# A change to a kernel

A Trainium2 kernel in Tile for eight cores. Each change is traced through the code before it is run; then its result is given, and at the end why.

## The inputs

From the reference program:

~~~python
D_MODEL = 2048
BATCH = 1
SEQ = 256
DEPTH = 2
N_MEM = 256
NUM_MIXERS = 2
N_A = (DEPTH + 1) // 2
N_B = DEPTH // 2
MIX_WIDTH = (3 * D_MODEL) // 4
XA_HEADS = 4
XA_WIDTH = D_MODEL - MIX_WIDTH
XA_DIM = XA_WIDTH // XA_HEADS
HGRN_HEAD_DIM = 128
HGRN_HEADS = MIX_WIDTH // HGRN_HEAD_DIM
GLA_HEADS = 4
GLA_KEY_WIDTH = MIX_WIDTH // 2
GLA_DK = GLA_KEY_WIDTH // GLA_HEADS
GLA_DV = MIX_WIDTH // GLA_HEADS
GLA_GATE_RANK = 16
GLA_GATE_NORMALIZER = 16.0
CHUNK = 64
D_FF = ((8 * D_MODEL // 3 + 255) // 256) * 256
EPS = 1e-6
HGRN_IN = 4 * MIX_WIDTH + XA_WIDTH
GLA_IN = 2 * GLA_KEY_WIDTH + 2 * MIX_WIDTH + GLA_GATE_RANK + XA_WIDTH
kernel_name = "hgrn2_gla_interleaved_memxattn_trunk"
_drawn_inputs = setup_float32
def setup_float32(seed: int = 0) -> dict:
    key = jax.random.key(0)
    ks = jax.random.split(key, 20)
    f32 = jnp.float32
    def nrm(k, shape, scale):
        return jax.random.normal(k, shape, f32) * scale
    def gain(k, shape):
        return 1.0 + 0.02 * jax.random.normal(k, shape, f32)
    return {
        "x": jax.random.normal(ks[0], (BATCH, SEQ, D_MODEL), f32),
        "mem": jax.random.normal(ks[1], (BATCH, N_MEM, D_MODEL), f32),
        "norm_mix": gain(ks[2], (DEPTH, D_MODEL)),
        "norm_ffn": gain(ks[3], (DEPTH, D_MODEL)),
        "norm_mem": gain(ks[4], (D_MODEL,)),
        "norm_final": gain(ks[5], (D_MODEL,)),
        "hgrn_w_in": nrm(ks[6], (N_A, D_MODEL, HGRN_IN), D_MODEL ** -0.5),
        "hgrn_lb_logits": nrm(ks[7], (N_A, MIX_WIDTH), 0.5),
        "hgrn_onorm": gain(ks[8], (N_A, HGRN_HEAD_DIM)),
        "gla_w_in": nrm(ks[9], (N_B, D_MODEL, GLA_IN), D_MODEL ** -0.5),
        "gla_w_gk": nrm(ks[10], (N_B, GLA_GATE_RANK, GLA_KEY_WIDTH), GLA_GATE_RANK ** -0.5),
        "gla_b_gk": nrm(ks[11], (N_B, GLA_KEY_WIDTH), 0.01),
        "gla_onorm": gain(ks[12], (N_B, GLA_DV)),
        "w_mem_kv": nrm(ks[13], (DEPTH, D_MODEL, 2 * XA_WIDTH), D_MODEL ** -0.5),
        "w_out": nrm(ks[14], (DEPTH, D_MODEL, D_MODEL), D_MODEL ** -0.5),
        "w_gate_up": nrm(ks[15], (DEPTH, D_MODEL, 2 * D_FF), D_MODEL ** -0.5),
        "w_down": nrm(ks[16], (DEPTH, D_FF, D_MODEL), D_FF ** -0.5),
    }
def setup_float32(seed=0):
    import zlib
    import numpy as np
    out = dict(_drawn_inputs(seed))
    spreads = {}
    factors = {'norm_ffn': 2.727,
     'norm_mem': 8.0,
     'norm_final': 7.528,
     'hgrn_onorm': 4.132,
     'gla_b_gk': 25.355,
     'gla_onorm': 40.937}
    for name, (base, spread) in spreads.items():
        noise = np.random.default_rng([zlib.crc32(name.encode()), seed]).standard_normal(out[name].shape)
        drawn = base * np.exp(spread * noise) if base else spread * noise
        out[name] = __import__('jax').numpy.asarray(drawn.astype(out[name].dtype))
    for name, factor in factors.items():
        out[name] = (out[name] * factor).astype(out[name].dtype)
    return out
def setup_inputs():
    return {k: jnp.asarray(v).astype(jnp.bfloat16) for k, v in setup_float32(0).items()}
~~~

## The kernel

This version passes the check below. Parts that the changes do not touch are left out, as marked.

~~~python
import concourse.bass as bass
from concourse import mybir
from concourse.masks import make_identity
BF = mybir.dt.bfloat16
F32 = mybir.dt.float32
ALU = mybir.AluOpType
AF = mybir.ActivationFunctionType
AX = mybir.AxisListType.X
D = 2048
T = 128
KT = 16
MIXW = 1536
FF = 704
EPS = 1e-6
ALL = [list(range(8))]
PIECE = 1024
HOP = 140
class Op:
    def __init__(self, eng, name, fn, args, kw):
        self.eng, self.fn, self.args, self.kw, self.ready = eng, fn, args, kw, None
        if "out" in kw:
            outs, rest = [kw["out"]], list(args)
# ... lines 23 to 25 left out
        for k, v in kw.items():
            if k == "accum_out":
                outs.append(v)
            elif k != "out" and hasattr(v, "tensor"):
                src.append(v)
        self.outs, self.src = [span(a) for a in outs], [span(a) for a in src]
# ... lines 32 to 34 left out
        if eng == "PE":
            self.cols = n * (2 if name == "matmul" and kw["rhs"].dtype == F32 else 1)
            self.cost = max(32, self.cols) * 0.515
            if any(h == 1 << 30 for _, _, h in self.src):
                self.cost = max(self.cost, 106)
        elif eng == "DVE":
            self.cost = (130 if name == "scalar_tensor_tensor" else 62) + n * (0.53 if name in ("tensor_scalar_max",) else 2.0 if name == "tensor_tensor_scan" else 1.06)
        elif eng == "ACT":
            fixed = [187 if hasattr(kw.get("bias"), "tensor") else 0, 144 if hasattr(kw.get("scale"), "tensor") else 0,
                     94 if name == "activation" else 51]
# ... lines 45 to 47 left out
def span(a):
    name, sz = a.tensor.name, 4 if a.dtype == F32 else 2
    if not isinstance(a.offset, int):
        return name, 0, 1 << 30
    lo = a.offset % a.ap[0][0] if a.ap[0][0] else a.offset
    return name, lo * sz, (lo + sum(st * (n - 1) for st, n in a.ap[1:]) + 1) * sz
class Token:
    count = 0
    def __init__(self):
        Token.count += 1
        self.tensor, self.name = self, f"token{Token.count}"
class Eng:
    def __init__(self, obj, eng):
        self.obj, self.eng = obj, eng
    def __getattr__(self, name):
        fn = getattr(self.obj, name)
        return lambda *a, **k: Op(self.eng, name, fn, a, k)
class Alloc:
    def __init__(self, tag, shape, name, dt=F32, reserve=0):
        self.tag, self.shape, self.name, self.dt, self.reserve = tag, shape, name, dt, reserve
class Sched:
    def __init__(self, psum):
        self.psum, self.live, self.freed = psum, {t: 0 for t in psum}, {t: [0] for t in psum}
        self.tag, self.free_at, self.wr, self.rd, self.ev, self.th, self.n = {}, {}, {}, {}, {}, [], 0
        self.free_at["DMA"], self.now = 1000, 0
        self.depth = 1060 * 1024
        self.cols, self.sent, self.wait = {}, {}, {}
    def load(self, o, n, small):
        t0 = max(self.free_at["DMA"], self.now + 1300)
        t = t0 + n / 333 * (2 if small else 1)
        self.free_at["DMA"] = t
        nm, lo, hi = span(o)
        self.wr.setdefault(nm, []).append((lo, hi, t + 900, "DMA"))
    def fire(self, name):
        self.ev[name] = self.now
    def spawn(self, prio, gen):
        self.n += 1
        th = {"p": prio, "n": self.n, "g": gen, "t": self.now, "x": None}
        self.step(th, None, True)
    def release(self, ap):
        nm = ap.tensor.name
        tag = self.tag.pop(nm)
        self.live[tag] -= 1
        self.freed[tag].append(max([r[2] for r in self.rd.get(nm, [])] + [r[2] for r in self.wr.get(nm, [])] + [0]))
    def step(self, th, val, first=False):
        try:
            x = next(th["g"]) if first else th["g"].send(val)
        except StopIteration:
            if not first:
                self.th.remove(th)
            return
        th["x"] = x
        if first:
            self.th.append(th)
    def ready(self, op, t):
        for nm, lo, hi in op.src:
            for a, b, e, g in self.wr.get(nm, ()):
                if a < hi and lo < b:
                    t = max(t, e + (HOP if g != op.eng else 0))
        for nm, lo, hi in op.outs:
            for rec in (self.wr, self.rd):
                for a, b, e, g in rec.get(nm, ()):
                    if a < hi and lo < b and g != op.eng:
                        t = max(t, e + HOP)
        return t
    def issue(self, th, op, t):
        self.now = t
        if op.eng == "PE":
            w = int(t // 3413)
            gap, o = t - self.free_at.get("PE", 0), op.args[0]
            if gap > 1000 and hasattr(op, "spare"):
                for i in range(int((gap - 300) * 0.6 / 66)):
                    self.warm(op.spare, False)
                    self.cols[w] = self.cols.get(w, 0) + 128
            elif gap > 1000 and op.kw.get("start") and o.dtype == F32 and len(o.shape) == 2 and o.shape[-1] >= 128:
                for i in range(int((gap - 300) * 0.6 / 66)):
                    self.warm(o[:, 0:128], True)
                    for j in range(3):
                        self.cols[w - j] = self.cols.get(w - j, 0) + (128 if (w - j) * 3413 < t - i * 110 < (w - j + 1) * 3413 else 0)
# ... lines 127 to 131 left out
        for rec, lst in ((self.rd, op.src), (self.wr, op.outs)):
            for nm, lo, hi in lst:
                old = rec.setdefault(nm, [])
                old[:] = [r for r in old if not (lo <= r[0] and r[1] <= hi)][-40:]
                old.append((lo, hi, e, op.eng))
        if op.eng == "POOL" and hasattr(op, "send"):
            nm, lo, hi = op.send
            i = self.sent[nm] = self.sent.get(nm, -1) + 1
            d = t + 60 + self.wait.get(nm.split("_")[0] + str(i), 1000)
            self.free_at["DMA"] = max(self.free_at["DMA"], d) + op.dur
            for rec in self.wr.values():
                rec[:] = [r[:2] + (r[2] + op.dur, "DMA") if r[3] == "DMA" and r[2] > d + 900 else r for r in rec]
            self.wr[nm] = [(0, 1 << 30, d + op.dur + 430 - HOP, "RDMA")]
        r = op.fn(*op.args, **op.kw)
        th["t"] = t
        self.step(th, r)
    def run(self):
        while self.th:
            cand = []
            for th in self.th:
                x = th["x"]
                if isinstance(x, str):
                    if x in self.ev:
                        cand.append((max(th["t"], self.ev[x]), th, None))
                elif isinstance(x, Alloc):
                    if self.live[x.tag] + x.reserve < self.psum[x.tag][1]:
                        cand.append((th["t"], th, None))
# ... lines 159 to 162 left out
            assert cand, [(t["x"] if isinstance(t["x"], str) else vars(t["x"]).get("name", "?")) for t in self.th]
            t, th, eng = min(cand, key=lambda c: (c[2] is not None, c[0], c[1]["p"]))
            x = th["x"]
            if isinstance(x, str):
                th["t"] = t
                self.now = max(t, self.now) if False else t
                self.step(th, None)
            elif isinstance(x, Alloc):
                pool, k = self.psum[x.tag]
                ap = pool.tile(x.shape, x.dt, name=x.name, tag=x.tag) if pool else Token()
# ... lines 173 to 178 left out
            else:
                best, slack = (t, th), 40 + (x.cost / 2 if eng != "PE" else 0)
                for c in cand:
                    if c[2] == eng and c[0] <= t + slack and c[1]["p"] < best[1]["p"]:
                        best = (c[0], c[1])
                t, th = best
# ... lines 185 to 190 left out
def input_shard_spec():
    return {}
def kernel(tc, ins, outs):
    nc = tc.nc
# ... lines 195 to 204 left out
    with ExitStack() as es:
        cst = es.enter_context(tc.tile_pool(name="cst", bufs=1))
        wp = es.enter_context(tc.tile_pool(name="wp", bufs=1))
        rp = es.enter_context(tc.tile_pool(name="rp", bufs=1))
        ap_ = es.enter_context(tc.tile_pool(name="act", bufs=1))
        pmm = es.enter_context(tc.tile_pool(name="pmm", bufs=5, space=bass.MemoryType.PSUM))
        psm = es.enter_context(tc.tile_pool(name="psm", bufs=3, space=bass.MemoryType.PSUM))
        wdmas = []
        def wdma(o, i):
# ... lines 214 to 220 left out
            for d, z in reversed(wdmas):
                tot += z
                if tot > S.depth and d is not ins_:
                    tc.add_manual_dep(ins_.ins, d.ins.name,
                                      mybir.DependencyInfo(mybir.DependencyClass.Sync, mybir.DependencyReason.DATA),
                                      reason="bounded prefetch queue")
                    break
            return ins_
        def act_t(shape, dt, tag, bufs=1):
            return ap_.tile(shape, dt, name=tag, tag=tag, bufs=bufs)
        WAIT = {'Q00': 1123, 'X10': 2694, 'X00': 443, 'P00': 533, 'Q01': 799, 'P10': 2549, 'Q10': 370, 'P01': 1700, 'Q02': 1300, 'X01': 1300, 'X11': 2300, 'KVB0': 1200, 'Q11': 1800, 'P02': 750, 'Q03': 600, 'P11': 700, 'Q12': 370, 'P03': 370, 'Q04': 370, 'X02': 868, 'X12': 540, 'Q13': 370}
        S = Sched({"mm": (pmm, 5), "sm": (psm, 3), "fx": (None, 2)})
        S.wait = WAIT
        mm = Eng(nc.tensor, "PE").matmul
        tr = Eng(nc.tensor, "PE").transpose
        V, A, G = Eng(nc.vector, "DVE"), Eng(nc.scalar, "ACT"), Eng(nc.gpsimd, "POOL")
        def after(ns, op):
            op.late = ns
            return op
        def bc(ap, axis, n):
            u = ap.unsqueeze(axis)
            s = list(u.shape)
            s[axis] = n
            return u.to_broadcast(s)
        xh = []
        for h in range(2):
            t = wp.tile([128, D], BF, name=f"x{h}", tag=f"gu{h}")
# ... lines 248 to 254 left out
        vec = cst.tile([33, 128], BF, name="vec")
# ... lines 256 to 260 left out
        vec2 = cst.tile([12, 128], BF, name="vec2")
        nc.gpsimd.memset(vec2[:], 0.0)
        xo = cst.tile([128, 2, 256], BF, name="xo")
# ... lines 264 to 272 left out
        idf = cst.tile([128, 128], F32, name="idf")
        make_identity(nc, idf[:])
        idb = cst.tile([128, 128], BF, name="idb")
        nc.vector.tensor_copy(idb[:], idf[:])
        onf = cst.tile([128, 128], F32, name="onf")
        nc.gpsimd.memset(onf[:], 1.0)
        onb = cst.tile([128, 128], BF, name="onb")
        nc.gpsimd.memset(onb[:], 1.0)
        epst = cst.tile([128, 1], F32, name="epst")
        nc.gpsimd.memset(epst[:], EPS)
        one1 = cst.tile([128, 1], F32, name="one1")
        nc.gpsimd.memset(one1[:], 1.0)
        reg = cst.tile([128, 8], BF, name="reg")
        nc.gpsimd.memset(reg[:], 0.0)
        reg2 = cst.tile([128, 1], BF, name="reg2")
        nc.vector.tensor_copy(reg2[:], reg[:, bass.ds(par, 1)])
        regp = psm.tile([128, 512], F32, name="regp", tag="sm")
        nc.tensor.matmul(regp[0:8, 0:1], lhsT=reg[:], rhs=reg[:, bass.ds(part, 1)], start=True, stop=True)
        S.warm = lambda o, first: nc.tensor.matmul(o, lhsT=idb[:, 0:o.shape[0]], rhs=onb[:], start=first, stop=first,
                                                   skip_group_check=not first)
        msk = cst.tile([128, 128], F32, name="msk")
        nc.gpsimd.memset(msk[:], 1.0)
        nc.gpsimd.affine_select(out=msk[:], in_=msk[:], compare_op=ALU.is_ge, fill=0.0, base=0,
                                pattern=[[1, 128]], channel_multiplier=-1)
        w0 = {}
        def W(o, i):
            op = Op("SP", "load", wdma, (o, i), {})
            op.src, op.outs, op.cost = [], [], 0
            op.ready = S.free_at["DMA"] - 3200
            return op
        def now(gen):
            try:
                while True:
                    op = next(gen)
                    op.fn(*op.args)
                    if len(wdmas) > 12 and small:
                        o_, i_ = small.pop()
                        nc.sync.dma_start(out=o_, in_=i_)
                        S.load(o_, 40000, False)
            except StopIteration as e:
                return e.value
        def load_win(key, tag, col, width, src, splits=2):
            parts = []
            n = KT // splits
            for s in range(splits):
                t = wp.tile([128, n, width], BF, name=f"{key}_{s}", tag=tag[s] if isinstance(tag, tuple) else f"{tag}_{s}")
                m = min(n, PIECE // width)
                for q in range(0, n, m):
                    q1 = min(q + m, n)
                    yield W(t[:, q:q1], src[(s * n + q) * 128:(s * n + q1) * 128, col].rearrange("(k p) c -> p k c", p=128))
                parts.append(t)
            f = lambda k, lo, hi: parts[k // n][:, k % n, lo:hi]
            f.parts = parts
            return f
        hin = ins["hgrn_w_in"][0]
        c0 = nc.sync.snap(pid * 128 + head * 128)
        def load_w0(nm, off):
            w0[nm] = now(load_win("w0" + nm, "win" + nm, bass.ds(c0 + off, 256), 256, hin))
        load_w0("f", MIXW)
        load_w0("q", 0)
        load_w0("i", 2 * MIXW)
        memr = wp.tile([64, D], BF, name="memr", tag="gu2")
        pair = nc.sync.snap(pid // 4)
        for c_ in range(2):
            cs = slice(c_ * 1024, c_ * 1024 + 1024)
            wdma(memr[:, cs], ins["mem"][0, bass.ds((pid % 4) * 64, 64), cs])
        wk0 = wp.tile([128, KT, 256], BF, name="wk0", tag="dn1")
        memT = wp.tile([128, KT, 64], BF, name="memT", tag="dnx")
        memf = wp.tile([128, KT, 64], F32, name="memf", tag="gu7")
        mscr = wp.tile([64, D], BF, name="mscr", tag="gu3")
        memL = wp.tile([128, KT, 64], BF, name="memL", tag="gu4")
        def load_mat(o, src, col):
            for k0 in range(0, KT, 4):
                yield W(o[:, k0:k0 + 4], src[k0 * 128:(k0 + 4) * 128, col].rearrange("(k p) c -> p k c", p=128))
        wk, wv = [lambda k, lo: wk0[:, k, lo:lo + 128]], []
        def load_kv(l):
            kv = ins["w_mem_kv"][l]
            if l == 0:
                yield from load_mat(wk0, kv, bass.ds(pair * 256, 256))
            else:
                f = yield from load_win("wk1", ("gu0", "gu1"), bass.ds(pair * 256, 256), 256, kv)
                wk.append(lambda k, lo: f(k, lo, lo + 128))
            g = yield from load_win(f"wv{l}", ("gu5", "gu6") if l == 0 else ("gu2", "gu3"), bass.ds(pair * 256 + 512, 256), 256, kv)
            wv.append(lambda k, lo: g(k, lo, lo + 128))
        now(load_kv(0))
        w0["x"] = now(load_win("w0x", "winx", bass.ds(head * 128 + 4 * MIXW, 128), 128, hin))
        load_w0("g", 3 * MIXW)
        vc = cst.tile([128, 33], F32, name="vc")
        vc2 = cst.tile([128, 12], F32, name="vc2")
        def vecs():
            ps = yield Alloc("sm", [128, 512], "pvec")
            pv_ = ps.bitcast(BF)[:, 0:33]
            yield tr(pv_, vec[:], idb[0:33, 0:33])
            yield V.tensor_copy(vc[:], pv_)
            S.release(ps)
            S.fire("vc")
        def rs_from_tok(ss_tok, tag, bufs=2, rt=None, n=128, late=0):
            lt = act_t([128, 1], F32, tag + "l")
            yield A.activation(lt[0:n], ss_tok, AF.Ln, bias=epst[0:n], scale=1.0 / D)
            if rt is None:
                rt = act_t([128, 1], F32, tag + "r", bufs)[0:n]
            yield A.activation(rt, lt[0:n], AF.Exp, scale=-0.5)
            dg = act_t([128, 128], F32, "dg", 2)
            yield V.tensor_scalar_mul(dg[0:n, 0:n], idf[0:n, 0:n], rt)
            pb = yield Alloc("sm", [128, 128], "prs")
            yield after(late, mm(pb[:, 0:n], lhsT=onf[0:n, :], rhs=dg[0:n, 0:n], start=True, stop=True))
            rb = act_t([128, n], F32, tag + "b", bufs)
            yield V.tensor_copy(rb[:], pb[:, 0:n])
            S.release(pb)
            return rt, rb
        def gain_T(src, col, hi, lo, done, pr):
            n = [0]
            def low(ps0, ps, g):
                tf = act_t([128, 8, T], F32, "asrc", 2)
                ks = slice(g * 8, g * 8 + 8)
                for k in range(8):
                    yield A.activation(tf[:, k], ps[:, k], AF.Copy, scale=vc[:, col + g * 8 + k:col + g * 8 + k + 1])
                S.release(ps0)
                yield G.tensor_tensor(lo[:, ks, :], tf[:], hi[:, ks, :], ALU.subtract)
                n[0] += 1
                if n[0] == 2:
                    S.fire(done + "lo")
            yield "vc"
            for g in range(2):
                ps0 = yield Alloc("mm", [128, 512], "pT")
                ps = ps0.bitcast(BF).rearrange("p (k t) -> p k t", t=T)
                for k in range(8):
                    yield tr(ps[:, k, :], src[:, (g * 8 + k) * 128:(g * 8 + k + 1) * 128], idb[:])
                ks = slice(g * 8, g * 8 + 8)
                yield V.tensor_tensor(hi[:, ks, :], ps, bc(vc[:, col + g * 8:col + g * 8 + 8], 2, T), ALU.mult)
                S.spawn(pr, low(ps0, ps, g))
            S.fire(done)
        xT, rt0, rb0, hres = [None] * 2, [None] * 2, [None] * 2, [None] * 2
        rt0t = cst.tile([128, 2], F32, name="rt0t")
        xT2 = wp.tile([128, 2, KT, T], BF, name="xT2", tag="dn0")
        xL2 = wp.tile([128, 2, KT, T], BF, name="xL2", tag="wo")
        def xrs(h):
            ss = act_t([128, 1], F32, f"ssx{h}")
            yield A.activation(xL2[:, h].rearrange("p k t -> p (k t)"), xh[h][:], AF.Square, accum_out=ss[:])
            S.fire(f"xsq{h}")
            rt0[h], rb0[h] = yield from rs_from_tok(ss[:], f"rs{h}", rt=rt0t[:, h:h + 1])
            S.fire(f"rs0{h}")
        def xprep(h):
            xT[h] = xT2[:, h]
            yield f"xsq{h}"
            yield from gain_T(xh[h], 0, xT[h], xL2[:, h], f"xT{h}", 12)
        def late():
# ... lines 420 to 436 left out
        P_, Q_, X_ = [], [], []
        for h in range(2):
            P_.append(rp.tile([128, 8, 2, T], BF, name=f"P{h}"))
            Q_.append(rp.tile([128, 8, 258], BF, name=f"Q{h}"))
            X_.append(rp.tile([128, 8, T], BF, name=f"X{h}"))
        KVB = rp.tile([128, 8, 2, 128], BF, name="KVB")
        cc = es.enter_context(tc.collective(replica_groups=ALL, sems=23, shared_outs=[t[:] for t in P_ + Q_ + X_ + [KVB]]))
        sems = list(cc.sems)
        def send(dst, src, repeat=None, rearrange=None):
            s = sems.pop(0)
            op = Op("POOL", "send", lambda d, x: cc.remote_dma_broadcast_einops(d, x, remote_sem=s, repeat=repeat,
                                                                                 rearrange=rearrange), (dst, src), {})
            n = 2 * 128 * 8 if repeat else 2 * 128
            for d in src.shape[1:]:
                n *= d
            op.outs, op.cost, op.send, op.dur = [], 60, span(dst), n / 360
            inc = yield op
            return s, inc, dst
        def recv(tk):
            op = Op("POOL", "recv", lambda d: cc.wait_inc(tk[0], tk[1], acquire=[d]), (tk[2],), {})
            op.src, op.cost = list(op.outs), 60
            yield op
        KT0 = act_t([128, 256], F32, "KT0")
        KT1 = act_t([128, 256], BF, "KT1")
        Vt1 = act_t([128, 2, 128], BF, "Vt1")
        nc.gpsimd.memset(Vt1[:, :, 0:64], 0.0)
        V0t = act_t([128, 2, 128], BF, "kvm")
        km = act_t([128, 258], BF, "km")
        nc.gpsimd.memset(km[:, 256:258], 0.0)
        mrs = [None, None]
        def mem_rs():
            yield "xT1"
            ss = act_t([128, 1], F32, "ssm")
            yield A.activation(mscr[:], memr[:], AF.Square, accum_out=ss[0:64])
            mrs[:] = yield from rs_from_tok(ss[0:64], "rm", 1, n=64)
            S.fire("mrs")
        def mem_prep():
            yield "vc"
            yield "xT1"
            ps0 = yield Alloc("mm", [128, 512], "mT")
            ps = ps0.bitcast(BF).rearrange("p (k t) -> p k t", t=64)
            for k in range(KT):
                yield tr(ps[:, k, :], memr[:, k * 128:(k + 1) * 128], idb[0:64, 0:64])
            S.fire("memr")
            yield V.tensor_tensor(memf[:], ps, bc(vc[:, 16:32], 2, 64), ALU.mult)
            S.release(ps0)
            yield A.copy(memT[:], memf[:])
            S.fire("memT")
            yield V.tensor_tensor(memL[:], memf[:], memT[:], ALU.subtract)
            S.fire("memTlo")
        def mem_kv(l):
            mt = memT
            if l == 1:
                yield "xq0"
                yield "kvw0"
                mt = wp.tile([128, KT, 64], BF, name="memT1", tag="winx_0")
                yield G.tensor_copy(mt[:], memT[:])
                S.fire("memT1")
            yield "memT" if l == 0 else "wkv1"
            kp = yield Alloc("mm", [128, 2, 64], f"kp{l}")
            if l == 0:
                vp = yield Alloc("mm", [128, 2, 64], "vp0")
            def prod(ps, w, m, first, last):
                for u in range(2):
                    for k in range(KT):
                        yield after(2500 if l == 1 and first and u == k == 0 else 0, mm(ps[:, u], lhsT=w(k, u * 128), rhs=m[:, k, :], start=first and u == 0 and k == 0,
                                 stop=last and k == KT - 1, skip_group_check=True))
            yield from prod(kp, wk[l], mt, True, l == 1)
            if l == 0:
                yield from prod(vp, wv[l], memT, True, True)
                yield "memTlo"
                yield from prod(kp, wk[l], memL, False, True)
                S.fire("kvw0")
            yield "mrs"
            rb2 = bc(mrs[1][:], 1, 2)
            two = lambda ap: ap.rearrange("p (u t) -> p u t", u=2)
            if l == 0:
                kf = act_t([128, 128], F32, "htmp")
                yield V.tensor_tensor(two(kf[:]), kp[:], rb2, ALU.mult)
                yield V.tensor_copy(km[:, 0:128], kf[:])
                yield V.tensor_tensor(km[:, 128:256], kf[:], km[:, 0:128], ALU.subtract)
                S.release(kp)
                tkk = yield from send(Q_[0][:], km[:], repeat="R p f -> S p R f")
                vm = act_t([128, 128], BF, "vm")
                yield V.tensor_tensor(two(vm[:]), vp[:], rb2, ALU.mult)
                S.release(vp)
                tkv = yield from send(X_[1][:], vm[:], repeat="R p f -> S p R f")
                tks = [tkk, tkv]
            else:
                kvm = act_t([128, 2, 128], BF, "kvm")
                yield V.tensor_tensor(two(kvm[:, 0]), kp[:], rb2, ALU.mult)
                S.release(kp)
                vp = yield Alloc("mm", [128, 2, 64], "vp1")
                yield from prod(vp, wv[l], mt, True, True)
                S.fire("kvw1")
                yield V.tensor_tensor(two(kvm[:, 1]), vp[:], rb2, ALU.mult)
                S.release(vp)
                tks = [(yield from send(KVB[:], kvm[:], repeat="R p a f -> S p R a f"))]
            S.fire(f"kvs{l}")
            yield from recv(tks[0])
            quart = lambda ap: ap.rearrange("p (q c) -> p q c", c=64)
            vf = act_t([128, 2, T], BF, "xPT", 1)[:].rearrange("p m t -> p (m t)") if l == 0 else \
                act_t([128, 258], BF, "km")[:, 0:256]
            if l == 0:
                src = lambda o: Q_[0][:, bass.ds(pairv, 4), bass.ds(subv + o, 64)]
                yield V.tensor_tensor(quart(KT0[:]), src(0), src(128), ALU.add)
                S.fire("kv0")
                yield from recv(tks[1])
                yield V.tensor_copy(quart(vf), X_[1][:, bass.ds(pairv, 4), bass.ds(subv, 64)])
            else:
                kvb = KVB[:].rearrange("p r a f -> p r (a f)")
                src = lambda o: kvb[:, bass.ds(pairv, 4), bass.ds(subv + o, 64)]
                yield V.tensor_copy(quart(KT1[:]), src(0))
                S.fire("kv1")
                yield V.tensor_copy(quart(vf), src(128))
            p0 = yield Alloc("sm", [128, 512], "pvT")
            pv_ = p0.bitcast(BF)[:, 0:256].rearrange("p (m d) -> p m d", m=2)
            for m in range(2):
                yield tr(pv_[:, m], vf[:, m * 128:m * 128 + 128], idb[:])
            if l == 0:
                yield V.tensor_copy(V0t[:], pv_)
            else:
                yield V.tensor_copy(Vt1[:, :, 64:128], pv_[:, :, bass.ds(par * 64, 64)])
            S.release(p0)
            S.fire(f"vt{l}")
        def xatt(l, qT, rt, K, vl, lo, dst):
            yield f"kv{l}"
            sc = yield Alloc("sm", [128, 256], "xsc")
            yield mm(sc[:], lhsT=qT[:], rhs=K[:], start=True, stop=True)
            s1 = act_t([128, 1], F32, "xsc1", 2)
            yield V.tensor_scalar_mul(s1[:], rt, 128.0 ** -0.5)
            mx = act_t([128, 1], F32, "xmx", 2)
            yield V.reduce_max(mx[:], sc[:], axis=AX)
            nb = act_t([128, 1], F32, "xnb", 2)
            yield V.tensor_scalar(nb[:], mx[:], s1[:], -1.0, ALU.mult, ALU.mult)
            Pt = act_t([128, 256], BF, "xP", 1)
            sm = act_t([128, 1], F32, "xsm", 2)
            yield A.activation(Pt[:], sc[:], AF.Exp, bias=nb[:], scale=s1[:], accum_out=sm[:])
            S.release(sc)
            ri = act_t([128, 1], F32, "xri", 2)
            yield V.reciprocal(ri[:], sm[:])
            Pn = act_t([128, 256], BF, "xPn", 1)
            yield V.tensor_scalar_mul(Pn[:], Pt[:], ri[:])
            pp0 = yield Alloc("sm", [128, 512], "xpT")
            pp = pp0.bitcast(BF)[:, 0:256].rearrange("p (m t) -> p m t", t=T)
            for m in range(2):
                yield tr(pp[:, m, :], Pn[:, m * 128:(m + 1) * 128], idb[:])
            PT = act_t([128, 2, T], BF, "xPT", 1)
            yield V.tensor_copy(PT[:], pp)
            S.release(pp0)
            yield f"vt{l}"
            op = yield Alloc("sm", [128, T], "xo")
            for m in range(2):
                yield mm(op[:], lhsT=vl(m), rhs=PT[:, m, :], start=m == 0, stop=m == 1)
            yield A.copy(dst, op[lo:128, :])
            S.release(op)
        def refs(c, nsub):
            return c[:].rearrange("p e (i s) -> p e i s", s=T // nsub)[:, :, :, T // nsub // 2 - 1]
        def decay_k(c, kk, np_, ne, nsub, scl):
            r = refs(c, nsub)
            ks = act_t([np_, ne, nsub, T], BF, "gks")
            for e in range(ne):
                dk = act_t([np_, nsub, T], F32, "gdk")
                for i in range(nsub):
                    yield V.tensor_scalar(dk[:, i], c[:, e], r[:, e, i:i + 1], 60.0 / scl, ALU.subtract, ALU.min)
                yield A.activation(dk[:], dk[:], AF.Exp, scale=scl)
                yield V.tensor_tensor(ks[:, e], dk[:], bc(kk[:, e], 1, nsub), ALU.mult)
            return ks
        def decay_q(c, np_, ne, nsub, scl):
            L = T // nsub
            dq = act_t([np_, ne, T], F32, "gdq")
            yield V.tensor_tensor(dq[:].rearrange("p e (i s) -> p e i s", s=L),
                                  c[:].rearrange("p e (i s) -> p e i s", s=L), bc(refs(c, nsub), 3, L), ALU.subtract)
            yield A.activation(dq[:], dq[:], AF.Exp, scale=-scl)
            return dq
        def decay_state_k(c, kk, np_, ne, scl):
            ncl = act_t([np_, ne], F32, "gncl")
            yield V.tensor_scalar_mul(ncl[:], c[:, :, T - 1], -scl)
            ed = act_t([np_, ne, T], F32, "ged")
            for e in range(ne):
                yield A.activation(ed[:, e], c[:, e], AF.Exp, scale=scl, bias=ncl[:, e:e + 1])
            kd = act_t([np_, ne, T], BF, "gkd")
            yield V.tensor_tensor(kd[:], ed[:], kk[:], ALU.mult)
            return kd
        def decay_inter_q(c, qs, np_, ne, scl):
            ei = act_t([np_, ne, T], F32, "ged")
            yield A.activation(ei[:], c[:], AF.Exp, scale=-scl)
            qi = act_t([np_, ne, T], BF, "gqi")
            yield V.tensor_tensor(qi[:], qs[:], ei[:], ALU.mult)
            return qi
        def softplus_neg(xc, n):
            yield A.activation(xc, xc, AF.Exp, scale=-1.0)
            yield A.activation(xc, xc, AF.Ln, bias=one1[0:n, :])
        def silu_parts(x, xc):
            yield from softplus_neg(xc[:], 128)
            yield A.activation(xc[:], xc[:], AF.Exp, scale=-1.0)
        def clamp_x(ps, rb, n, tag):
            xs = act_t([128, n, T], F32, tag + "x", 2)
            yield V.tensor_tensor(xs[:], ps, bc(rb[:], 1, n), ALU.mult)
            xc = act_t([128, n, T], F32, tag + "c", BUFC.get(tag, 2))
            yield V.tensor_scalar_max(xc[:], xs[:], -40.0)
            return xs, xc
        BUFC = {}
        S0, S1 = [None], [None]
# ... lines 641 to 656 left out
        def evac0(h, nm, ps):
            yield f"rs0{h}"
            if nm == "f":
# ... lines 660 to 662 left out
                pr0[h]["f"] = xc
            elif nm == "i":
                v = act_t([128, 256], BF, "v", 2)
                yield A.activation(v[:], ps[:].rearrange("p a t -> p (a t)"), AF.Copy, scale=rt0[h])
# ... lines 667 to 671 left out
        def state0(kd, v):
# ... lines 673 to 680 left out
            for e in range(2):
                yield mm(sp_[:, e], lhsT=kdt[:, e], rhs=v[:, e * 128:(e + 1) * 128], start=True, stop=True)
            St = act_t([128, 2, T], BF, "S0")
            yield V.tensor_copy(St[:], sp_[:])
# ... lines 685 to 687 left out
        def gate0(h):
            yield f"g0{h}"
            if h == 1:
                yield "hgrn00"
            xg, sg = pr0[h]["g"]
            yield from silu_parts(xg, sg)
            gg = act_t([128, 2, T], F32, "gg")
            yield V.scalar_tensor_tensor(gg[:], xg[:], vc[:, 32:33], sg[:], ALU.mult, ALU.mult)
            pr0[h]["gg"] = gg
            S.fire(f"gg0{h}")
        def qsilu0(h):
            yield f"q0{h}"
            xq, sq_ = pr0[h]["q"]
            yield from silu_parts(xq, sq_)
            yield V.tensor_tensor(xq[:], xq[:], sq_[:], ALU.mult)
            pr0[h]["qs"] = xq
            S.fire(f"qs0{h}")
        def hgrn(h, ysend):
# ... lines 706 to 708 left out
            P = pr0[h]
# ... lines 710 to 730 left out
            for e in range(2):
                for i in range(4):
                    yield mm(sT[:, e, i * 32:(i + 1) * 32], lhsT=ks[:, e, i, :], rhs=qp[:, e, i * 32:(i + 1) * 32],
                             start=True, stop=True)
            AT = act_t([128, 2, T], BF, "AT")
            yield V.tensor_tensor(AT[:], sT[:], bc(msk[:], 1, 2), ALU.mult)
# ... lines 737 to 744 left out
            for e in range(2):
                yield mm(o[:, e], lhsT=v[:, e * 128:(e + 1) * 128], rhs=AT[:, e], start=True, stop=h == 0)
                if h == 1:
                    yield mm(o[:, e], lhsT=S0[0][:, e], rhs=qi[:, e], start=False, stop=True)
            sq = act_t([128, 2, T], BF, "sq", 2)
            yield A.activation(sq[:], o[:], AF.Square)
# ... lines 751 to 757 left out
            sb = yield Alloc("sm", [128, 2, T], "ssb")
            yield mm(sb[:], lhsT=onb[:], rhs=sq[:], start=True, stop=True)
            rr = act_t([128, 2, T], F32, "grr")
            yield A.activation(rr[:], sb[:], AF.Ln, bias=epst[:], scale=1.0 / 128)
# ... lines 762 to 769 left out
        def xatt0():
# ... lines 771 to 775 left out
            for k in range(KT):
                ks = slice(k * T, k * T + T)
                yield mm(ps[:], lhsT=w0["x"](k, 0, 128), rhs=xTd[:, ks], start=k == 0, stop=False)
                yield mm(ps[:], lhsT=w0["x"](k, 0, 128), rhs=xLd[:, ks], start=False, stop=k == KT - 1)
            S.fire("xq0")
            qT = act_t([128, T], F32, "xq0T")
# ... lines 782 to 790 left out
        def in1(h):
# ... lines 792 to 794 left out
            P = pr1[h]
            def tile(ps, nm, lo, hi):
                for k in range(KT):
                    yield mm(ps, lhsT=w[nm](k, lo, hi), rhs=hT(k), start=k == 0, stop=k == KT - 1)
            def query():
                yield "w1x"
                X = yield Alloc("mm", [128, T], f"X1{h}", reserve=1)
                yield from tile(X[:], "x", 0, 128)
                S.fire(f"x1i{h}")
                S.spawn(3 + h, evac1(h, "x", X))
# ... lines 805 to 825 left out
        def evac1(h, nm, ps):
            yield f"rs10{h}"
            P, rb, rt = pr1[h], st[h]["rb"], st[h]["rt"]
            if nm == "k":
                P["kk"] = t = act_t([96, 2, T], F32, "kk", 2)
                yield V.tensor_tensor(t[:], ps[:], bc(rb[0:96, :], 1, 2), ALU.mult)
            elif nm == "q":
                P["qs"] = t = act_t([96, 2, T], F32, "qx", 2)
                yield V.scalar_tensor_tensor(t[:], ps[:], 192.0 ** -0.5, bc(rb[0:96, :], 1, 2), ALU.mult, ALU.mult)
            elif nm == "v":
                vs = act_t([128, 384], BF, "v1s")
                yield A.activation(vs[:], ps[:], AF.Copy, scale=rt)
# ... lines 838 to 841 left out
                yield V.tensor_copy(v[:, 192:384], vs[:, bass.ds((1 - par) * 192, 192)])
            elif nm == "g":
                yield f"glow{h}"
                P["gx"] = yield from clamp_x(ps[:], rb, 2, "g")
            else:
                P["xqT"] = t = act_t([128, T], BF, "xqT", 2)
                yield A.copy(t[:], ps[:])
            if ps is not None:
                S.release(ps)
            S.fire(f"{nm}e1{h}")
        def gate1(h):
            yield f"ge1{h}"
            if h == 1:
                yield "gla10"
            P = pr1[h]
            xs, sg = P["gx"]
            yield from silu_parts(xs, sg)
            gg = act_t([128, 2, T], F32, "gg")
            for e in range(2):
                yield V.scalar_tensor_tensor(gg[:, e], xs[:, e], vc2[:, 10 + e:11 + e], sg[:, e], ALU.mult, ALU.mult)
            P["gg"] = gg
            S.fire(f"gg1{h}")
        def state1(kd, v):
# ... lines 865 to 872 left out
            for e in range(2):
                sp_ = yield Alloc("sm", [96, 384], "pS1")
                yield mm(sp_[:], lhsT=kdt[:, e], rhs=v[:], start=True, stop=True)
                yield V.tensor_copy(St[:, e], sp_[:])
                S.release(sp_)
            S1[0] = St
            S.fire("S1")
        def gla(h, ysend):
# ... lines 881 to 889 left out
            for j in range(2):
                yield mm(gk[:, j], lhsT=wgk[:, j * 96:(j + 1) * 96], rhs=gl[:], start=True, stop=True)
            sp = act_t([96, 2, T], F32, "fc", 2)
            for j in range(2):
# ... lines 894 to 916 left out
            AT = act_t([128, 2, T], BF, "AT")[:, 0]
# ... lines 918 to 926 left out
            for j in range(3):
                yield mm(o[:, j], lhsT=v[:, j * 128:(j + 1) * 128], rhs=AT, start=True, stop=h == 0)
                if h == 1:
                    for e in range(2):
                        yield mm(o[:, j], lhsT=S1[0][:, e, j * 128:(j + 1) * 128], rhs=qi[:, e], start=False, stop=e == 1)
            sq = act_t([128, 3, T], BF, "sq", 2)
            yield A.activation(sq[:], o[:], AF.Square)
# ... lines 934 to 949 left out
        def xatt1(h):
            yield f"xe1{h}"
            if h == 1:
                yield "xatt10"
            yield from xatt(1, pr1[h]["xqT"], st[h]["rt"], KT1, lambda m: Vt1[:, m, :], 64, ys[h][64:128, 1, :])
            S.fire(f"xatt1{h}")
            yield f"gla1{h}"
            tky[h] = yield from send(P_[h][:], ys[h][:], repeat="R p a t -> S p R a t")
            S.fire(f"y1{h}")
        st = [{}, {}]
        def put_ss(msg, p):
            yield V.tensor_copy(msg[:, 256:257], p)
            yield V.tensor_tensor(msg[:, 257:258], p, msg[:, 256:257], ALU.subtract)
# ... lines 963 to 982 left out
        def load_out0():
            w = ins["w_out"][0]
            t = wp.tile([128, 16, 256], BF, name="wo0", tag="wo")
            for k0 in range(0, 16, 4):
                yield W(t[:, k0:k0 + 4], w[k0 * 128:(k0 + 4) * 128, own].rearrange("(k p) c -> p k c", p=128))
            return t
        def out0(h):
            yield "late"
# ... lines 991 to 999 left out
            for a in range(2):
                cs = slice(a * 128, a * 128 + 128)
                for hd in range(4):
                    yield mm(ps[:, a], lhsT=wo0[:, 12 + hd, cs], rhs=X_[0][:, 2 * hd + h, :],
                             start=a == 0 and hd == 0, stop=False, skip_group_check=True)
            yield from recv(tky[h])
            for a in range(2):
                cs = slice(a * 128, a * 128 + 128)
                for hd in range(12):
                    j, m = hd // 3, hd % 3
                    R, e = (2 * j, m) if m < 2 else (2 * j + 1, 1)
                    op = after(3000 if h and a == hd == 0 else 0,
                               mm(ps[:, a], lhsT=wo0[:, hd, cs], rhs=P_[h][:, R, e, :], start=False, stop=hd == 11,
                                  skip_group_check=True))
                    op.spare = ps4[:, 3]
                    yield op
# ... lines 1016 to 1020 left out
        def load_out1():
            w = ins["w_out"][1]
            yr = w[0:1536, own].rearrange("(r q) c -> q r c", q=192)
            t = wp.tile([128, 2, 8, 256], BF, name="wo1", tag="wo")
            for r0 in (0, 4):
                rs_ = slice(r0, r0 + 4)
                yield W(t[:, 0, rs_], yr[0:128, rs_])
                yield W(t[0:64, 1, rs_], yr[128:192, rs_])
                yield W(t[64:128, 1, rs_], w[1536 + r0 * 64:1536 + (r0 + 4) * 64, own].rearrange("(r p) c -> p r c", p=64))
            return t
        def out1(h):
            yield "wo1"
# ... lines 1033 to 1035 left out
            for a in range(2):
                cs = slice(a * 128, a * 128 + 128)
                for r in range(8):
                    for e in range(2):
                        yield after(3000 if h and a == r == e == 0 else 0,
                                    mm(ps[:, a], lhsT=wo1[:, e, r, cs], rhs=P_[h][:, r, e, :],
                                       start=r == 0 and e == 0, stop=r == 7 and e == 1))
            hn = hres[h]
            yield V.tensor_tensor(hn[:], ps[:], hn[:], ALU.add)
            S.release(ps)
            yield from h_exchange(h, hn, 4, "f1")
        def load_gu(l, free=()):
# ... lines 1048 to 1050 left out
            for s in range(8):
# ... lines 1052 to 1054 left out
                t = wp.tile([128, 2, 2 * FF], BF, name=f"gu{l}_{s}", tag=f"gu{s}")
# ... lines 1056 to 1062 left out
        at2 = [cst.tile([128, 2, T], BF, name=f"at2_{h}") for h in range(2)]
# ... lines 1064 to 1066 left out
        def load_dnx0():
            nonlocal dnx
            dnx = wp.tile([128, D], BF, name="dnx", tag="dnx")
            nc.gpsimd.memset(dnx[64:128, :], 0.0)
            yield W(dnx[0:64, :], ins["w_down"][0][bass.ds(pid * FF + 640, 64), :])
        def load_dn(l):
            w = ins["w_down"][l]
            tl = []
            for s in range(4):
                if s % 2 == 0:
                    tt = wp.tile([128, 2, 5, 512], BF, name=f"dn{l}_{s}", tag=f"dn{s // 2}")
# ... lines 1078 to 1087 left out
        BANKS = [[0, 128, 768, 896], [256, 384, 1024, 1152], [512, 640, 1280]]
        def gu(l, h):
# ... lines 1090 to 1092 left out
            st[h]["at"] = [None] * 3
            by_k = l == 0 and h == 0
            bk = [None] * 3
            def one(b, k):
                for j, lo in enumerate(BANKS[b]):
                    yield mm(bk[b][:, j, :], lhsT=w(k, lo), rhs=hT(k),
                             start=k == 0 and j == 0, stop=k == KT - 1, skip_group_check=True)
            if by_k:
                for b in range(3):
# ... lines 1102 to 1139 left out
        def dn(l, h):
# ... lines 1141 to 1148 left out
            def part(s, k0, k1):
                for k in range(k0, k1):
                    for j in range(4):
                        col = s * 512 + j * 128
                        if last:
                            col = (s % 2) * 1024 + j * 256 + (s // 2) * 128
                        lh = w[col // 512][:, k, col % 512:col % 512 + 128] if k < 5 else dnx[:, col:col + 128]
                        yield mm(ps[s][:, j], lhsT=lh, rhs=at[k // 2][:, k % 2, :], start=k == 0 and j == 0, stop=k == 5,
                                 skip_group_check=True)
            def copy(s):
                if last:
                    dst = src[:].rearrange("p s a t -> p (s a) t")[:, s * 4:s * 4 + 4]
                else:
                    dst = src[:, 2 * s:2 * s + 2].rearrange("p s a t -> p (s a) t")
                yield (A.copy(dst, ps[s][:]) if s % 2 == 0 else V.tensor_copy(dst, ps[s][:]))
                S.release(ps[s])
                left[0] -= 1
                if last and left[0] == 2:
                    S.fire(f"dnc_a{l}")
                if left[0] == 0:
                    S.fire(f"dnc{l}{h}")
# ... lines 1170 to 1187 left out
            S.fire(f"dn{l}{h}")
            if not last:
                yield f"dnc{l}{h}"
                S.spawn(2 + h if l == 0 else 20, reduce(l, h, src))
# ... lines 1192 to 1212 left out
        def reduce(l, h, src):
            tk = yield from send(P_[h][:], src[:], rearrange="R p S a t -> S p R a t")
            yield from recv(tk)
            ht = act_t([128, 2, T], F32, "htmp")
            yield V.reduce_sum(ht[:].rearrange("p a t -> p (a t)"), P_[h][:].rearrange("p r a t -> p (a t) r"), axis=AX)
            yield V.tensor_tensor(ht[:], ht[:], bc(st[h]["rb"][:], 1, 2), ALU.mult)
            hn = hres[h]
            yield V.tensor_tensor(hn[:], ht[:], hn[:], ALU.add)
            if l == 0:
                yield from h_exchange(h, hn, 2, "10")
            else:
                yield from final(h, hn)
        def final(h, hn):
# ... lines 1226 to 1228 left out
            for a in range(2):
                yield mm(pt[:, a * 128:(a + 1) * 128], lhsT=hn[:, a], rhs=dgain[:, a], start=True, stop=True)
            for a in range(2):
                yield mm(pt[:, 256:257], lhsT=sq[:, a], rhs=onb[:, 0:1], start=a == 0, stop=a == 1)
# ... lines 1233 to 1244 left out
            fo = wp.tile([128, 8, 256], BF, name=f"fo{h}", tag=f"gu{h}")
# ... lines 1246 to 1252 left out
        gl = cst.tile([128, T], BF, name="gl")
        nc.gpsimd.memset(gl[:], 0.0)
        wgk = cst.tile([128, 192], BF, name="wgk")
        nc.gpsimd.memset(wgk[:], 0.0)
        dgain = cst.tile([128, 2, 128], F32, name="dgain")
# ... lines 1258 to 1261 left out
        def loader():
            nonlocal wo0, wo1
            yield "xT1lo"
            yield from load_gu(0, ((2, "memr"), (3, "wo0"), (4, "kvw0")))
            yield "in01"
            yield "memT1"
# ... lines 1268 to 1281 left out
            yield "gue01"
            yield from load_kv(1)
            S.fire("wkv1")
            yield "dn01"
# ... lines 1286 to 1294 left out
        def load_wo0():
            nonlocal wo0
            yield "xq0"
            wo0 = yield from load_out0()
            S.fire("wo0")
# ... lines 1300 to 1324 left out
        E = mybir.EngineType
# ... lines 1326 to 1328 left out
~~~

## The check

Each version is built for the chip and then run in the instruction-level simulator with its race detector on. The run must end, and the outputs must be finite and agree with the reference within bounds. A version can fail by a data race, a semaphore race, a deadlock, NaN or inf, wrong values, a read of memory that it has not written, or a refusal by the build. The simulator fills memory that was never written with NaN and refuses most reads of bytes that still belong to an earlier tile. Tile gives a tile its slot at its first write; tiles of one tag take their slots in the order in which the code first writes them, while other ready work may be reordered; a deadlock over slots is found when the kernel is built. The race detector takes semaphore waits and drains, with what follows from them, as order. Queue order serves between TensorE's matmuls and transposes, except in the row-tile case below; on another engine it does not order a compute instruction's write after an earlier compute instruction's read, whatever the distance. It also counts as data races, when nothing orders them, two engines on one PSUM bank and 32-partition quadrant, reads included; two matmuls from different row tiles of one tiling mode into one bank and quadrant; and two Pool instructions in which different Q7 cores both read or both write the same 16 partitions, the cores being counted from each operand's start partition. A wait on an engine's compute instruction covers its earlier compute instructions. Most reads of SBUF or PSUM bytes last written under another tensor's name are refused, padding included.

## Change 1, to the kernel above

~~~diff
--- before.py
+++ after.py
@@ -345,18 +345,21 @@
             for k0 in range(0, KT, 4):
                 yield W(o[:, k0:k0 + 4], src[k0 * 128:(k0 + 4) * 128, col].rearrange("(k p) c -> p k c", p=128))
         wk, wv = [lambda k, lo: wk0[:, k, lo:lo + 128]], []
-        def load_kv(l):
+        def load_kv(l, k=True, v=True):
             kv = ins["w_mem_kv"][l]
-            if l == 0:
+            if k and l == 0:
                 yield from load_mat(wk0, kv, bass.ds(pair * 256, 256))
-            else:
+            elif k:
                 f = yield from load_win("wk1", ("gu0", "gu1"), bass.ds(pair * 256, 256), 256, kv)
                 wk.append(lambda k, lo: f(k, lo, lo + 128))
+            if not v:
+                return
             g = yield from load_win(f"wv{l}", ("gu5", "gu6") if l == 0 else ("gu2", "gu3"), bass.ds(pair * 256 + 512, 256), 256, kv)
             wv.append(lambda k, lo: g(k, lo, lo + 128))
-        now(load_kv(0))
+        now(load_kv(0, v=False))
+        load_w0("g", 3 * MIXW)
         w0["x"] = now(load_win("w0x", "winx", bass.ds(head * 128 + 4 * MIXW, 128), 128, hin))
-        load_w0("g", 3 * MIXW)
+        now(load_kv(0, k=False))
         vc = cst.tile([128, 33], F32, name="vc")
         vc2 = cst.tile([128, 12], F32, name="vc2")
         def vecs():
@@ -494,8 +497,6 @@
                 S.fire("memT1")
             yield "memT" if l == 0 else "wkv1"
             kp = yield Alloc("mm", [128, 2, 64], f"kp{l}")
-            if l == 0:
-                vp = yield Alloc("mm", [128, 2, 64], "vp0")
             def prod(ps, w, m, first, last):
                 for u in range(2):
                     for k in range(KT):
@@ -503,10 +504,8 @@
                                  stop=last and k == KT - 1, skip_group_check=True))
             yield from prod(kp, wk[l], mt, True, l == 1)
             if l == 0:
-                yield from prod(vp, wv[l], memT, True, True)
                 yield "memTlo"
                 yield from prod(kp, wk[l], memL, False, True)
-                S.fire("kvw0")
             yield "mrs"
             rb2 = bc(mrs[1][:], 1, 2)
             two = lambda ap: ap.rearrange("p (u t) -> p u t", u=2)
@@ -517,6 +516,9 @@
                 yield V.tensor_tensor(km[:, 128:256], kf[:], km[:, 0:128], ALU.subtract)
                 S.release(kp)
                 tkk = yield from send(Q_[0][:], km[:], repeat="R p f -> S p R f")
+                vp = yield Alloc("mm", [128, 2, 64], "vp0")
+                yield from prod(vp, wv[l], memT, True, True)
+                S.fire("kvw0")
                 vm = act_t([128, 128], BF, "vm")
                 yield V.tensor_tensor(two(vm[:]), vp[:], rb2, ALU.mult)
                 S.release(vp)
@@ -535,7 +537,7 @@
             S.fire(f"kvs{l}")
             yield from recv(tks[0])
             quart = lambda ap: ap.rearrange("p (q c) -> p q c", c=64)
-            vf = act_t([128, 2, T], BF, "xPT", 1)[:].rearrange("p m t -> p (m t)") if l == 0 else \
+            vf = KT1[:] if l == 0 else \
                 act_t([128, 258], BF, "km")[:, 0:256]
             if l == 0:
                 src = lambda o: Q_[0][:, bass.ds(pairv, 4), bass.ds(subv + o, 64)]
~~~

### Trace

1. The diff in order.
 - `load_kv(l, k=True, v=True)` can load either half alone. The preamble issues wk0 (tag dn1), then w0g, then w0x, then wv0 (tags gu5, gu6).
 - `vp0` (pool pmm, tag mm, [128,2,64] F32) is no longer allocated beside `kp0`.
 - The vp product and `S.fire("kvw0")` leave the place between the memT and memL products of kp.
 - They return after `send(Q_[0][:], km[:])`, with the allocation in front.
 - At l == 0 `vf` becomes `KT1[:]` instead of a new tile of tag xPT.

2. Does the split generator load each half once? `load_kv(0, v=False)` takes `if k and l == 0`, yields four pieces of wk0 (k0 = 0, 4, 8, 12), and returns at `if not v`. `now` catches StopIteration and ignores the empty value. `load_kv(0, k=False)` skips both branches and runs load_win with n = 8, width 256, m = min(8, 1024//256) = 4: two pieces per half, four in all, then appends `wv[0]`. The loader's `load_kv(1)` has both defaults true, so `wk[1]` and `wv[1]` are appended as before. The parameter `k` meets only `lambda k, lo`, which has its own `k`. Counts are unchanged: one wk and one wv per layer.

3. Does the new load order meet a slot held by something unread? wk0 uses dn1, g uses wing_0/1, x uses winx_0/1, wv0 uses gu5/gu6. Among printed first uses, x0/x1 hold gu0/gu1, memr gu2, mscr gu3, memL gu4, memf gu7. None of these four loads waits on a release by compute. `wdma` is partly left out, but its printed loop walks `reversed(wdmas)` and so adds dependencies only on earlier DMAs, which cannot form a cycle with later ones. `now` pops `small` by the length of wdmas, and the number of pieces is the same as before, so the small loads are still all issued. Tile waits on the DMA before a matmul reads wv0; order of arrival is only time.

4. Is kp still accumulated correctly? First product: `start` only at u == 0, k == 0, with `last` False, so no stop. u = 0 columns 0–63 take k = 0..15; u = 1 columns 64–127 begin without start, on bits the first matmul cleared across the bank, and so overwrite, then add. The Trainium skill's PSUM page gives that rule: the first-matmul flag clears the whole 2 KiB bank on the written quadrants, and a later unflagged write overwrites where the bit is clear. The memL product has first False, so k = 0..15 add to both halves; stop falls at k = 15. The vp product no longer sits between, and it was in another bank anyway. kp closes correctly.

5. Is vp correct in its new place? It is allocated after `S.release(kp)`, possibly in kp's own bank. kp's last reader is `tensor_tensor(two(kf[:]), kp[:], rb2, ...)` on VectorE, since the next two operations read kf and km. If the slot is reused, Tile makes vp's first matmul wait for that read. vp's first matmul has start True, so any bits and data left by kp do not matter; the two column halves then behave as in step 4. Its operands are `wv[0]` halves, with k // 8 selecting the part, and memT, written by `A.copy`. The warm-up insertion into a matmul's own output needs `o.shape[-1] >= 128`, and the other one needs an op with `spare`; here the shape is [128, 64] and no `spare` is set, so no filler lands in vp.

6. Can the later allocation jam the five mm banks? The thread holds no mm bank while waiting for vp0, since kp was released, so it needs just one free. Holders that wait on vt0 would be the danger. `out0` may hold a bank for h = 0 and one for h = 1 while the X_[0] message is pending; its allocation lines are left out. That is two of five on the plain reading. gu(0,0) needs three banks, but its input comes through out0's exchange, hence after vt0. Evacuations of in0 wait `rs0{h}`, which does not depend on kvw0. So no printed cycle closes on vp0, though the left-out lines leave a little uncertainty.

7. Does firing kvw0 later starve or free anything wrongly? Printed waiters: `load_gu(0, ... (4, "kvw0"))` and mem_kv(1). memL (gu4) is last read by the memL product, before kvw0; wv0 (gu5, gu6) by the vp product, immediately before it. So a gu load at slot 4 and later is still written after both in code order, and Tile releases the slots after those matmuls. memT (dnx) is read by vp and by the memT1 copy, which waits kvw0; the loader waits "memT1" before continuing. vp itself waits on nothing those loads produce: wv0 was loaded in the preamble.

8. Do the two sends and receives still match across cores? Both sends happen before `yield from recv(tks[0])`, as before: each pops its own entry of `sems`. All cores run the same schedule, so the pops agree. Could Pool meet a recv between the two sends that needs vm? X_[0] is such a message, since xatt waits `vt0`; but the xatt0 send cannot be written before vt0, and out0 cannot usefully receive it before. vm's send depends only on vp and mrs, so no peer's message is needed for it. km is read by its send and next overwritten in layer 1, and Tile tracks that.

9. Can a later remote write hit X_[1] or Q_[0] before a peer has read them? KT0's add reads Q_[0], and vf's copy reads X_[1]. Later exchanges follow out0, whose attention message from every peer contains the product of that peer's KT0 and V0t. V0t is computed from vf. Receiving those messages therefore proves the reads done. The move makes vm later but leaves this chain whole.

10. Is KT1 safe as scratch? Its shape is [128, 256] BF, 512 bytes per partition, the size of the old vf. `quart` gives [128, 4, 64], matching `X_[1][:, ds(pairv,4), ds(subv,64)]`. All 256 columns are written before the two transposes read 0–127 and 128–255; their bf16 output matches the bf16 view. Is there an overwrite by layer 1? `V.tensor_copy(quart(KT1[:]), src(0))` comes after "wkv1", which follows "gue01", which follows layer 0's attention and so V0t. Program order is thus transposes first, and Tile orders VectorE behind TensorE's reads. xatt(1) waits "kv1", fired after the layer-1 write, so it reads the keys, not the old values.

11. Does dropping the xPT tile disturb that tag? Its only printed use left is xatt's `PT`, with bufs 1, written after Pn's transposes and read by the output matmuls. One user fewer removes a wait and adds none. The other scratch tags, htmp, vm and kvm, keep their order.

12. Weighing: no fault stands. The riskiest new access is the layer-0 value write into KT1, closed by "kv1" and the "gue01" chain in step 10. Next is the vp0 allocation, closed by holding nothing while it waits and by a fresh start flag. The remaining doubt is a bank or slot cycle in left-out lines. The forecast is that the kernel passes.

Verdict before the run: it passes the check (chance of passing: 86 in 100).

### Result

The version passed the check.

## Why change 1 passed

A near version deadlocked:

~~~text
concourse.bass_interp.DeadlockException: Deadlock detected!
Tile xPT_864 (needed by I-943, InstTensorCopy from kernel.py::145) is waiting for a slot of tag 'xPT' (without tag= or offset=, a tile's tag is its name) of pool 'act' (bufs=1); all of that tag's slots are held by xPT_931.
Tile wk1_0_1756 (needed by I-1760, InstDMACopy from kernel.py::217) is waiting for a slot of tag 'gu0' of pool 'wp' (bufs=1); all of that tag's slots are held by gu0_0_677.
If the tiles on a line above must be live at the same time, raise bufs= for their tag or give some of them another tag.
[cut]
~~~

From that version to this one:

~~~diff
--- before.py
+++ after.py
@@ -538,5 +538,5 @@
             yield from recv(tks[0])
             quart = lambda ap: ap.rearrange("p (q c) -> p q c", c=64)
-            vf = act_t([128, 2, T], BF, "xPT", 1)[:].rearrange("p m t -> p (m t)") if l == 0 else \
+            vf = KT1[:] if l == 0 else \
                 act_t([128, 258], BF, "km")[:, 0:256]
             if l == 0:
~~~

The place most likely to break was the single `xPT` slot. `vf` is written by `V.tensor_copy(quart(vf), X_[1][...])`, which must follow the value send, and this change puts the `vp0` allocation and the value product between the key send and that send. `PT` in `xatt` also uses `xPT` with one buffer, and `xatt` waits only `kv0` before its scores; `vt0` is awaited after `yield V.tensor_copy(PT[:], pp)`. `kv0` is fired before the `vf` copy, so `PT` can be written first in code order.

The near version shows that: `xPT_864`, needed by a TensorCopy, waits for a slot held by `xPT_931`. The message does not name the variables, but `vf` is created before `kv0` fires and layer 0's `PT` only after it, and the one-line repair takes `vf` alone off the tag: 864, the lower number, is `vf` and 931 is `PT`. `PT` is released only after `mm(op[:], lhsT=vl(m), rhs=PT[:, m, :], ...)`, which reads `V0t`, made from `vf`: a cycle.

`vf = KT1[:] if l == 0` closes it. `vf` then needs no slot of `xPT`, leaving `PT` as the tag's only printed user. `KT1` has the right size, and its layer-1 write comes after `wkv1`, past `gue01`. The waiting `wk1_0_1756` on `gu0` is likely a consequence. The rule, a tile takes its slot at its first write, comes from the check's text.

On a chip. No chip run of this version is shown, and a pass in the simulator leaves that open.

The trace in hindsight. The forecast was right, but the deciding hazard was only brushed. Step 10 proves the `KT1` reuse safe. Step 11, "removes a wait and adds none", is true, yet never asks what that wait would have done: with `vf` and `PT` in one slot, `PT` written first is released only after `V0t` is read, and `V0t` needs `vf`. Step 12 ranks the `KT1` write as riskiest for its overwrite.

Step 1 is false in placing `S.fire("kvw0")` between the memT and memL products of kp: only the vp product stood there, and the fire came after the memL product. Step 3's "so the small loads are still all issued" rests on left-out lines: how many small entries exist is not printed, and the equal piece count shows only that `now` pops as many as before. Steps 6 and 8 rest partly on left-out lines of `out0` and `xatt0`; the pass settles the doubt about a build-time slot or bank cycle.

To carry over. When a change delays one user of a single-buffer tag, check whether another user can now be written first while its release depends on the delayed one; here moving the delayed value to another buffer, idle until layer 1, broke that cycle.
